# Hybrid two-branch convolution block with RMS norms and gated feed-forward layer

A Trainium2 kernel in Tile, and a series of changes to it. Each change is traced through the code, then its result is given.

The kernel projects 1040 tokens through `w_in` into a short-convolution branch and a 31-tap gated branch, applies `w_out`, and adds the normalised result to `x`. Each float32 operand of the large products is split into a high and a low float32r part, and `mm3` forms a product from three matmuls accumulated in PSUM. The gate, up and down products use a seven-product block scheme whose intermediate tiles pass through DRAM tensors `gd`, while `a_side` prepares operands `LEAD = 2` steps ahead of the matmuls. Dependencies between engines and the reuse of pool slots follow each tile's recorded accesses. Apart from the final `leave4` calls, the feed-forward part runs under `tc.manual_schedule()`, so the order of its lines also fixes which transfer waits behind which on `nc.sync`.

## The inputs

The reference program's inputs, by name, type and shape:

~~~text
x: float32 [1, 1024, 1024]
meta_tokens: float32 [16, 1024]
pre_mix_norm: float32 [1, 1024]
w_in: float32 [1, 1024, 2560]
conv_a_w: float32 [1, 3, 512]
conv_b_w: float32 [1, 31, 512]
conv_b_bias: float32 [1, 512]
ln_b_gain: float32 [1, 512]
ln_b_bias: float32 [1, 512]
w_out: float32 [1, 1024, 1024]
post_mix_norm: float32 [1, 1024]
pre_ffn_norm: float32 [1, 1024]
w_gate: float32 [1, 1024, 2816]
w_up: float32 [1, 1024, 2816]
w_down: float32 [1, 2816, 1024]
post_ffn_norm: float32 [1, 1024]
~~~

## The kernel

This version passes the check below.

~~~python
from contextlib import ExitStack
import concourse.bass as bass
import concourse.tile as tile
from concourse import mybir
from concourse.masks import make_identity
from concourse._compat import with_exitstack
F32 = mybir.dt.float32
F32R = mybir.dt.float32r
I32 = mybir.dt.int32
AF = mybir.ActivationFunctionType
ALU = mybir.AluOpType
PSUM = bass.MemoryType.PSUM
P = 128
D = 1024
SEQ = 1024
META = 16
PAD = 4
TT = PAD + META + SEQ
T3 = TT // 3
CA = 3
CB = 31
TC = SEQ + CA - 1
C3 = TC // 3
G0 = CB - 1 - META - PAD
DFF = 2816
KD = D // P
NF = DFF // P
NP = NF // 2
HALF = SEQ // 2
RMS_EPS = 1e-6
LN_EPS = 1e-5
MAGIC = 1597463007.0
RSCALE = -1.0 / 8192.0
LOW = 2000
HEAD = (1, 6, 7, 7)
O_MIX = 0
O_CA = O_MIX + KD
O_CB = O_CA + 4 * CA
O_CBB = O_CB + 4 * CB
O_LG = O_CBB + 4
O_LB = O_LG + 4
NPAR = O_LB + 4
@with_exitstack
def hybrid_block(ctx: ExitStack, tc: tile.TileContext, xT, x, w_in, w_out, w_gate, w_up, w_down, par, g_post, g_ffn, g_out, out):
    nc = tc.nc
    const = ctx.enter_context(tc.tile_pool(name="const", bufs=1))
    dram = ctx.enter_context(tc.tile_pool(name="dram", bufs=1, space=bass.MemoryType.DRAM))
    wp = ctx.enter_context(tc.tile_pool(name="wp", bufs=3))
    xg = ctx.enter_context(tc.tile_pool(name="xg", bufs=8))
    sm = ctx.enter_context(tc.tile_pool(name="sm", bufs=2))
    tp = ctx.enter_context(tc.tile_pool(name="tp", bufs=5))
    pa = ExitStack()
    aux = pa.enter_context(tc.tile_pool(name="aux", bufs=2, space=PSUM))
    ident = const.tile([P, P], F32, name="ident")
    make_identity(nc, ident)
    pw = aux.tile([P, 512], F32, tag="a", name="warm")
    for i in range(12):
        nc.tensor.matmul(pw[:, :P], ident, ident, start=True, stop=True)
    ones = const.tile([P, P], F32, name="ones")
    nc.vector.memset(ones, 1.0 / 512.0)
    pr = const.tile([P, NPAR], F32, name="pr")
    def big(name, dt=F32R, pool=None):
        return (pool or xg).tile([P, 2 * TT if pool is None else 4 * HALF], dt, tag="x", name=name)
    def blocks(t):
        return t[:, : 4 * HALF].rearrange("p (a b) -> p a b", a=4)
    def load_unit(src, name):
        ws = wp.tile([P, D], F32, tag="ws", name=f"ws_{name}", bufs=3)
        nc.sync.dma_start(ws, src)
        return ws
    def split_unit(ws, name, eng=None):
        wh = wp.tile([P, D], F32R, tag="wh", name=f"wh_{name}")
        wl = wp.tile([P, D], F32R, tag="wl", name=f"wl_{name}")
        nc.scalar.copy(wh, ws)
        (eng or nc.gpsimd).tensor_tensor(wl, ws, wh.bitcast(F32), op=ALU.subtract)
        return wh, wl
    def unit(src, name, eng=None):
        return split_unit(load_unit(src, name), name, eng)
    def mm3(o, lh, ll, rh, rl, start, stop, again=False):
        nc.tensor.matmul(o, lh, rh, start=start, stop=False, skip_group_check=again)
        nc.tensor.matmul(o, lh, rl, start=False, stop=False, skip_group_check=again)
        nc.tensor.matmul(o, ll, rh, start=False, stop=stop, skip_group_check=again)
    def rsqrt_n(ss, inv_n, eps, n, name, more=None):
        v = sm.tile([P, 16], F32, tag="v", name=f"v_{name}")
        b = sm.tile([P, 16], I32, tag="b", name=f"b_{name}")
        s = sm.tile([P, 16], F32, tag="s", name=f"s_{name}")
        t = sm.tile([P, 16], F32, tag="tt", name=f"t_{name}")
        v, b, s, t = v[:, :n], b[:, :n], s[:, :n], t[:, :n]
        nc.vector.tensor_scalar(v, ss, inv_n, eps, op0=ALU.mult, op1=ALU.add)
        if more is not None:
            nc.vector.tensor_scalar(v, more, inv_n, v, op0=ALU.mult, op1=ALU.add)
        nc.vector.tensor_scalar(b, v.bitcast(I32), 1, None, op0=ALU.logical_shift_right)
        nc.vector.tensor_scalar(s.bitcast(I32), b, -1.0, MAGIC, op0=ALU.mult, op1=ALU.add)
        for k in (3.0, 12.0, 768.0):
            if n == 1:
                nc.vector.tensor_scalar(t, s, v, s, op0=ALU.mult, op1=ALU.mult)
            else:
                nc.vector.tensor_tensor(t, s, s, op=ALU.mult)
                nc.vector.tensor_tensor(t, t, v, op=ALU.mult)
            nc.vector.scalar_tensor_tensor(s, t, k, s, op0=ALU.subtract, op1=ALU.mult)
        return s
    p1 = ExitStack()
    ya = ExitStack()
    yap = ya.enter_context(tc.tile_pool(name="yap", bufs=8, side="right"))
    gp = p1.enter_context(tc.tile_pool(name="gp", bufs=4))
    ct = p1.enter_context(tc.tile_pool(name="ct", bufs=2))
    ps1 = p1.enter_context(tc.tile_pool(name="ps1", bufs=2, space=PSUM))
    def units_in(m):
        return w_in[m]
    M_B, M_C, M_H, M_V, M_G = 0, 4, 8, 12, 16
    nc.scalar.dma_start(pr, par)
    xhb = [big(f"xh{j}").rearrange("p (a b) -> p a b", a=2) for j in range(4)]
    xlb = [big(f"xl{j}").rearrange("p (a b) -> p a b", a=2) for j in range(4)]
    for t in xhb + xlb:
        nc.gpsimd.memset(t[:, :, :PAD].bitcast(F32), 0.0)
    xh = [xhb[k // 2][:, k % 2, :] for k in range(KD)]
    xl = [xlb[k // 2][:, k % 2, :] for k in range(KD)]
    def load_x(k):
        t = tp.tile([P, TT], F32, tag="t", name=f"xs{k}")[:, PAD:]
        nc.sync.dma_start(t, xT[k])
        return t
    w0 = {}
    for n in ("g0", "v0"):
        w0[n] = [wp.tile([P, D], dt, tag=tag, name=f"{tag}_in_{n}", bufs=3) for dt, tag in ((F32, "ws"), (F32R, "wh"), (F32R, "wl"))]
    def load_w0(n, m, c):
        nc.sync.dma_start(w0[n][0][:, c], units_in(m)[:, c])
    def split_w0(n, c):
        ws, wh, wl = w0[n]
        nc.scalar.copy(wh[:, c], ws[:, c])
        nc.vector.tensor_tensor(wl[:, c], ws[:, c], wh[:, c].bitcast(F32), op=ALU.subtract)
    sa = [gp.tile([P, G0 + TT], F32, tag="g", name=f"sa{j}")[:, G0 + PAD :] for j in range(2)]
    def split_x(k):
        h, l, t = xh[k][:, PAD:], xl[k][:, PAD:], xs[k]
        g = pr[:, O_MIX + k : O_MIX + k + 1]
        nc.scalar.activation(h, t, AF.Copy, scale=g)
        nc.vector.scalar_tensor_tensor(l, t, g, h.bitcast(F32), op0=ALU.mult, op1=ALU.subtract)
    def square_x(k):
        t = xs[k]
        if k < 2:
            nc.scalar.activation(sa[k], t, AF.Square)
        else:
            nc.scalar.activation(t, t, AF.Square)
            j = int(k in (3, 5))
            (nc.vector, nc.gpsimd)[j].tensor_tensor(sa[j], sa[j], t, op=ALU.add)
    xs = {}
    cut = [slice(0, 2 * P), slice(2 * P, D)]
    for j in range(2):
        load_w0("g0", M_G, cut[j])
        xs[j] = load_x(j)
        load_w0("v0", M_V, cut[j])
    for k in range(2, KD):
        xs[k] = load_x(k)
    for j in range(2):
        split_w0("g0", cut[j])
        split_x(j)
        split_w0("v0", cut[j])
    for k in range(KD):
        if k >= 2:
            split_x(k)
        square_x(k)
    wg0, wv0 = w0["g0"][1:], w0["v0"][1:]
    pg0 = ps1.tile([P, 3, 512], F32, tag="p", name="p_g0")
    pv0 = ps1.tile([P, 3, 512], F32, tag="p", name="p_v0")
    def mm_k(p, w, k, t0, n, parts):
        ks = slice(k * P, (k + 1) * P)
        for j in range(parts):
            ts_ = slice(t0 + j * n, t0 + (j + 1) * n)
            mm3(p[:, j, :n], w[0][:, ks], w[1][:, ks], xh[k][:, ts_], xl[k][:, ts_], k == 0, k == KD - 1)
    for k in range(KD):
        mm_k(pg0, wg0, k, 0, T3, 3)
        mm_k(pv0, wv0, k, 0, T3, 3)
    NT = SEQ // P
    ss = aux.tile([P, 512], F32, tag="a", name="ss_x")
    nc.vector.tensor_tensor(sa[0], sa[0], sa[1], op=ALU.add)
    for i in range(NT + 1):
        c = slice(META + i * P, META + (i + 1) * P) if i < NT else slice(0, META)
        nc.tensor.matmul(ss[: c.stop - c.start, i : i + 1], sa[0][:, c], ones[:, :1], start=True, stop=True)
    sx = sm.tile([P, 16], F32, tag="sx", name="sx")
    nc.gpsimd.memset(sx, 1.0)
    nc.vector.tensor_copy(sx[:, :NT], ss[:, :NT])
    nc.vector.tensor_copy(sx[:META, NT : NT + 1], ss[:META, NT : NT + 1])
    rx = rsqrt_n(sx[:, : NT + 1], 512.0 / D, RMS_EPS, NT + 1, "x")
    rB = gp.tile([P, TT], F32, tag="rB", name="rB", bufs=1)
    nc.gpsimd.memset(rB[:, :PAD], 0.0)
    for i0, i1 in ((NT, NT + 1), (0, 4), (4, 8)):
        pb = aux.tile([P, 512], F32, tag="a", name=f"pb_x{i0}")
        for i in range(i0, i1):
            n = P if i < NT else META
            nc.tensor.transpose(pb[:, (i - i0) * P : (i - i0) * P + n], rx[:n, i : i + 1].broadcast_to([n, P]), ident[:n, :n])
        n = META if i0 == NT else 512
        o = PAD if i0 == NT else PAD + META + i0 * P
        nc.scalar.activation(rB[:, o : o + n], pb[:, :n], AF.Copy, scale=RSCALE)
    r2 = gp.tile([P, TT], F32, tag="r2", name="r2", bufs=1)
    nc.gpsimd.tensor_tensor(r2, rB, rB, op=ALU.mult)
    rB3 = rB.rearrange("p (a b) -> p a b", a=3)
    gpad = []
    def glu(a, pgt, pvt, first):
        sg = tp.tile([P, TT], F32, tag="t", name=f"sg{a}")
        sg3 = sg.rearrange("p (a b) -> p a b", a=3)
        if first:
            nc.scalar.copy(sg3, pgt[:, :, :T3])
            vs = tp.tile([P, TT], F32, tag="t", name=f"vs{a}")
            nc.scalar.copy(vs.rearrange("p (a b) -> p a b", a=3), pvt()[:, :, :T3])
            nc.vector.tensor_tensor(sg, sg, rB, op=ALU.mult)
        else:
            nc.vector.tensor_tensor(sg3, pgt[:, :, :T3], rB3, op=ALU.mult)
        nc.scalar.activation(sg, sg, AF.Sigmoid)
        nc.gpsimd.tensor_tensor(sg, sg, rB, op=ALU.mult)
        gt = gp.tile([P, G0 + TT], F32, tag="g", name=f"g{a}")
        nc.gpsimd.memset(gt[:, :G0], 0.0)
        if first:
            nc.vector.tensor_tensor(gt[:, G0:], vs, sg, op=ALU.mult)
        else:
            nc.vector.tensor_tensor(gt[:, G0:].rearrange("p (a b) -> p a b", a=3), pvt()[:, :, :T3], sg3, op=ALU.mult)
        gpad.append(gt)
    z = [gp.tile([P, SEQ], F32, tag="z", name=f"z{a}") for a in range(4)]
    wb = lambda a, j: pr[:, O_CB + a * CB + j : O_CB + a * CB + j + 1]
    def conv_head(a):
        nc.scalar.activation(z[a], gpad[a][:, 0:SEQ], AF.Identity, scale=wb(a, 0), bias=pr[:, O_CBB + a : O_CBB + a + 1])
        for j in range(1, HEAD[a]):
            t = ct.tile([P, SEQ], F32, tag="ct", name=f"ct{a}{j}")
            nc.scalar.activation(t, gpad[a][:, j : j + SEQ], AF.Copy, scale=wb(a, j))
            nc.gpsimd.tensor_tensor(z[a], z[a], t, op=ALU.add)
    def conv_tail(pieces, psum=True):
        if psum:
            acc = [aux.tile([P, 512], F32, tag="a", name=f"acc{a}{hf}") for a, hf in pieces]
        else:
            acc = [z[a][:, hf * HALF : (hf + 1) * HALF] for a, hf in pieces]
        first = min(HEAD[a] for a, hf in pieces)
        for j in range(first, CB):
            for (a, hf), p in zip(pieces, acc):
                if j < HEAD[a]:
                    continue
                o = z[a][:, hf * HALF : (hf + 1) * HALF]
                s = gpad[a][:, hf * HALF + j : hf * HALF + j + HALF]
                nc.vector.scalar_tensor_tensor(o if j == CB - 1 else p, s, wb(a, j), o if j == HEAD[a] else p, op0=ALU.mult, op1=ALU.add)
    yh, yl = [None] * 8, [None] * 8
    yb = {}
    def chunk_sum(t, src):
        nc.vector.tensor_tensor(t, src(0), src(1), op=ALU.add)
        nc.vector.tensor_tensor(t, t, src(2), op=ALU.add)
        nc.vector.tensor_tensor(t, t, src(3), op=ALU.add)
        return t
    def spread(col, name):
        pb = aux.tile([P, 512], F32, tag="a", name=f"pb_{name}")
        for i in range(4):
            nc.tensor.transpose(pb[:, i * P : (i + 1) * P], col[:, i : i + 1].broadcast_to([P, P]), ident)
        return pb
    def layer_norm(hf):
        hs = slice(hf * HALF, (hf + 1) * HALF)
        zs = chunk_sum(ct.tile([P, SEQ], F32, tag="ct", name=f"zs{hf}")[:, :HALF], lambda a: z[a][:, hs])
        pm = aux.tile([P, 512], F32, tag="a", name=f"pm{hf}")
        nc.tensor.matmul(pm, ones, zs, start=True, stop=True)
        sq = [ct.tile([P, SEQ], F32, tag="ct", name=f"sq{hf}{i}") for i in range(2)]
        for a in range(4):
            nc.vector.tensor_tensor(z[a][:, hs], z[a][:, hs], pm, op=ALU.subtract)
            nc.scalar.activation(sq[a // 2][:, (a % 2) * HALF : (a % 2 + 1) * HALF], z[a][:, hs], AF.Square)
        vs = chunk_sum(sq[0][:, :HALF], lambda a: sq[a // 2][:, (a % 2) * HALF : (a % 2 + 1) * HALF])
        pst = aux.tile([P, 512], F32, tag="a", name=f"pst{hf}")
        for i in range(4):
            nc.tensor.matmul(pst[:, i : i + 1], vs[:, i * P : (i + 1) * P], ones[:, :1], start=True, stop=True)
        var = sm.tile([P, 16], F32, tag="var", name=f"var{hf}")
        nc.vector.tensor_copy(var[:, :4], pst[:, :4])
        r = rsqrt_n(var[:, :4], 1.0, LN_EPS, 4, f"ln{hf}")
        pv = spread(r, f"r{hf}")
        for a in range(4):
            if yh[4 + a] is None:
                if a % 2 == 0:
                    for j in "hl":
                        yb[j] = big(f"yb{j}{a}")[:, : 2 * SEQ].rearrange("p (a b) -> p a b", a=2)
                yh[4 + a] = yb["h"][:, a % 2, :]
                yl[4 + a] = yb["l"][:, a % 2, :]
            zz = z[a][:, hs]
            nc.vector.scalar_tensor_tensor(zz, zz, RSCALE, pv, op0=ALU.mult, op1=ALU.mult)
            nc.scalar.activation(zz, zz, AF.Silu, scale=pr[:, O_LG + a : O_LG + a + 1], bias=pr[:, O_LB + a : O_LB + a + 1])
            nc.scalar.copy(yh[4 + a][:, hs], zz)
            nc.vector.tensor_tensor(yl[4 + a][:, hs], zz, yh[4 + a][:, hs].bitcast(F32), op=ALU.subtract)
    def later():
        return tc.high_priority(offset=-LOW)
    glu(0, pg0, lambda: pv0, True)
    with later():
        conv_head(0)
    def proj(m, name, t0, n, parts):
        w = unit(units_in(m), name)
        p = ps1.tile([P, 3, 512], F32, tag="p", name=f"p_{name}")
        for k in range(KD):
            mm_k(p, w, k, t0, n, parts)
        return p
    def background(a):
        with later():
            conv_head(a)
            if a == 1:
                conv_tail([(0, 0), (0, 1)])
            elif a == 2:
                conv_tail([(1, 0), (2, 0)])
            elif a == 3:
                conv_tail([(3, 0), (1, 1)])
    for a in range(1, 4):
        pgt = proj(M_G + a, f"in_g{a}", 0, T3, 3)
        glu(a, pgt, lambda: proj(M_V + a, f"in_v{a}", 0, T3, 3), False)
        background(a)
    T0 = PAD + META
    rC = r2[:, T0 - CA + 1 :]
    rS = rB[:, T0:]
    for a in range(4):
        pc = proj(M_C + a, f"in_c{a}", T0 - CA + 1, C3, 3)
        cs = tp.tile([P, TT], F32, tag="t", name=f"cs{a}")[:, :TC]
        cs3 = cs.rearrange("p (a b) -> p a b", a=3)
        nc.scalar.copy(cs3, pc[:, :, :C3])
        nc.gpsimd.tensor_tensor(cs, cs, rC, op=ALU.mult)
        ph = proj(M_H + a, f"in_h{a}", T0 - CA + 1, C3, 3)
        nc.vector.tensor_tensor(cs3, ph[:, :, :C3], cs3, op=ALU.mult)
        wa = lambda j: pr[:, O_CA + a * CA + j : O_CA + a * CA + j + 1]
        cv = tp.tile([P, TT], F32, tag="t", name=f"cv{a}")[:, :SEQ]
        nc.scalar.activation(cv, cs[:, 0:SEQ], AF.Copy, scale=wa(0))
        for j in range(1, CA):
            u = tp.tile([P, TT], F32, tag="t", name=f"u{a}{j}")[:, :SEQ]
            nc.scalar.activation(u, cs[:, j : j + SEQ], AF.Copy, scale=wa(j))
            nc.gpsimd.tensor_tensor(cv, cv, u, op=ALU.add)
        nc.gpsimd.tensor_tensor(cv, cv, rS, op=ALU.mult)
        pb = proj(M_B + a, f"in_b{a}", T0, HALF, 2)
        cv2 = cv.rearrange("p (a b) -> p a b", a=2)
        nc.vector.tensor_tensor(cv2, pb[:, 0:2, :], cv2, op=ALU.mult)
        h = yap.tile([P, SEQ], F32R, tag="y", name=f"yh{a}")
        l = yap.tile([P, SEQ], F32R, tag="y", name=f"yl{a}")
        nc.scalar.copy(h, cv)
        nc.vector.tensor_tensor(l, cv, h.bitcast(F32), op=ALU.subtract)
        yh[a], yl[a] = h, l
        if a == 1:
            layer_norm(0)
            with later():
                conv_tail([(2, 1), (3, 1)], psum=False)
    gB = {}
    for name, src in (("post", g_post), ("ffn", g_ffn)):
        t = tp.tile([P, TT], F32, tag="t", name=f"gB_{name}")[:, :D]
        nc.scalar.dma_start(t, src.broadcast_to([P, D]))
        nc.scalar.mul(t, t, RSCALE)
        gB[name] = t
    layer_norm(1)
    p1.close()
    bp = ctx.enter_context(tc.tile_pool(name="bp", bufs=2))
    p2 = ExitStack()
    hp = p2.enter_context(tc.tile_pool(name="hp", bufs=4))
    ps2 = pa.enter_context(tc.tile_pool(name="ps2", bufs=6, space=PSUM))
    jp = ya.enter_context(tc.tile_pool(name="jp", bufs=2))
    hd = [dram.tile([P, D], F32, tag=f"hd{i}", name=f"hd{i}") for i in range(KD)]
    def leave_psum(i, p):
        jk = jp.tile([P, D], F32, tag="jk", name=f"jk{i}")
        s1 = sm.tile([P, 16], F32, tag="s1", name=f"s1_{i}", bufs=3)
        for q in range(2):
            d = slice(q * 512, (q + 1) * 512)
            sq = jp.tile([P, 512], F32, tag="sq", name=f"sq{i}{q}")
            nc.scalar.activation(sq, p[q], AF.Square, accum_out=s1[:, q : q + 1])
            nc.vector.tensor_tensor(jk[:, d], p[q], gB["post"][:, d], op=ALU.mult)
        return jk, s1
    def post_mix(i, jk, s1):
        h = hp.tile([P, D], F32, tag="h", name=f"h{i}")
        nc.sync.dma_start(h, x[i * P : (i + 1) * P, :])
        r1 = rsqrt_n(s1[:, 0:1], 1.0 / D, RMS_EPS, 1, f"pm{i}", s1[:, 1:2])
        nc.vector.scalar_tensor_tensor(h, jk, r1, h, op0=ALU.mult, op1=ALU.add)
        nc.sync.dma_start(hd[i], h)
        return h
    raw = {}
    def ffn_norm(i, h):
        n = tp.tile([P, TT], F32, tag="t", name=f"hn{i}")[:, :D]
        s2 = sm.tile([P, 16], F32, tag="s2", name=f"s2_{i}")
        nc.scalar.activation(n, h, AF.Square, accum_out=s2[:, 0:1])
        r2 = rsqrt_n(s2[:, 0:1], 1.0 / D, RMS_EPS, 1, f"pf{i}")
        nc.vector.scalar_tensor_tensor(n, h, r2, gB["ffn"], op0=ALU.mult, op1=ALU.mult)
        return n
    def residual_x(i):
        h = hp.tile([P, D], F32, tag="h", name=f"h{i}")
        nc.sync.dma_start(h, x[i * P : (i + 1) * P, :])
        return h
    def norm_two(grp, left, hs):
        v = sm.tile([P, 16], F32, tag="s2", name="late1")
        for q, i in enumerate(grp):
            nc.vector.tensor_tensor(v[:, q : q + 1], left[i][1][:, 0:1], left[i][1][:, 1:2], op=ALU.add)
        r = rsqrt_n(v[:, :2], 1.0 / D, RMS_EPS, 2, "pml")
        v2 = sm.tile([P, 16], F32, tag="s2", name="late2")
        n = {}
        for q, i in enumerate(grp):
            nc.vector.scalar_tensor_tensor(hs[i], left[i][0], r[:, q : q + 1], hs[i], op0=ALU.mult, op1=ALU.add)
            n[i] = tp.tile([P, TT], F32, tag="t", name=f"hn{i}")[:, :D]
            nc.scalar.activation(n[i], hs[i], AF.Square, accum_out=v2[:, q : q + 1])
            nc.sync.dma_start(hd[i], hs[i])
        r = rsqrt_n(v2[:, :2], 1.0 / D, RMS_EPS, 2, "pfl")
        for q, i in enumerate(grp):
            nc.vector.scalar_tensor_tensor(n[i], hs[i], r[:, q : q + 1], gB["ffn"], op0=ALU.mult, op1=ALU.mult)
        return n
    def turn(i, n):
        c = slice((i % 4) * P, (i % 4 + 1) * P)
        for q in range(2):
            pt = aux.tile([P, 512], F32, tag="a", name=f"pt{i}_{q}")
            for k in range(4):
                nc.tensor.transpose(pt[:, k * P : (k + 1) * P], n[:, (4 * q + k) * P : (4 * q + k + 1) * P], ident)
            p4 = pt.rearrange("p (a b) -> p a b", a=4)
            nc.scalar.copy(raw[q, i // 4][:, :, c], p4)
            if (q, i // 4) == (0, 0):
                nc.vector.tensor_copy(B11[0][:, :, c], p4)
                nc.vector.tensor_tensor(B11[1][:, :, c], p4, B11[0][:, :, c].bitcast(F32), op=ALU.subtract)
    B11 = [blocks(big(f"B11{j}", pool=bp)) for j in "hl"]
    for q, t in ((0, 0), (1, 1), (0, 1), (1, 0)):
        raw[q, t] = blocks(big(f"raw{q}{t}", F32))
    for grp in ((0, 1, 2), (3, 4, 5), (6, 7)):
        pm = {i: [ps2.tile([P, 512], F32, tag="p", name=f"po{i}{q}") for q in range(2)] for i in grp}
        for k in range(KD):
            w = unit(w_out[k], f"o{grp[0]}_{k}")
            for i in grp:
                c = slice(i * P, (i + 1) * P)
                for q in range(2):
                    d = slice(q * 512, (q + 1) * 512)
                    mm3(pm[i][q], yh[k][:, c], yl[k][:, c], w[0][:, d], w[1][:, d], k == 0, k == KD - 1)
        left = {i: leave_psum(i, pm[i]) for i in grp}
        if grp[-1] < KD - 1:
            for i in grp:
                turn(i, ffn_norm(i, post_mix(i, *left[i])))
    st = psf = None
    def bank(name):
        return (psf or ps2).tile([P, 512], F32, tag="p", name=name)
    def piece(name):
        return st.tile([P, 512], F32, tag="s", name=name)
    def add(o, a, b, eng=None):
        (eng or nc.vector).tensor_tensor(o, a, b, op=ALU.add)
    def sub(o, a, b, eng=None):
        (eng or nc.vector).tensor_tensor(o, a, b, op=ALU.subtract)
    def mul(o, a, b, eng=None):
        (eng or nc.vector).tensor_tensor(o, a, b, op=ALU.mult)
    n_ops = [0]
    def operand(src, name):
        t = wp.tile([P, 2, 512], F32R, tag=("wh", "wl")[n_ops[0] % 2], name=f"op_{name}")
        n_ops[0] += 1
        nc.scalar.copy(t[:, 0, :], src)
        sub(t[:, 1, :], src, t[:, 0, :].bitcast(F32))
        return t
    def split_big(src, name, pools):
        o = [blocks(big(f"{name}{j}", pool=p)) for j, p in zip("hl", pools)]
        for h in range(2):
            s = slice(2 * h, 2 * h + 2)
            nc.scalar.copy(o[0][:, s, :], src[:, s, :])
            sub(o[1][:, s, :], src[:, s, :], o[0][:, s, :].bitcast(F32))
        return o
    def halves(f, o, a, b):
        for h in range(2):
            s = slice(2 * h, 2 * h + 2)
            f(o[:, s, :], a[:, s, :], b[:, s, :])
    names = ("A11", "A12", "A22", "S1", "S2", "S3", "S4")
    gd = {n: [dram.tile([P, 512], F32, tag=f"gd{n}_{j}", name=f"gd{n}_{j}") for j in range(NP)] for n in names}
    class Pair:
        def __init__(self, j):
            self.j, self.u, self.pb, self.v = j, {}, {}, {}
            if j >= 2:
                for i in range(2):
                    self.load(i)
        def load(self, i):
            j = self.j
            for m, src in enumerate((w_gate, w_up)):
                if (m + i) % 2 if j >= 2 else i == 1 or (m, j) == (0, 0):
                    t = tp.tile([P, TT], F32, tag="t", name=f"u{j}{m}{i}")[:, :D]
                else:
                    t = wp.tile([P, D], F32, tag="ws", name=f"u{j}{m}{i}")
                nc.sync.dma_start(t, src[i * NP + j])
                self.u[m, i] = t
        def a_side(self, n, m):
            a11, a12 = self.u[m, 0][:, :512], self.u[m, 0][:, 512:]
            if n not in (1, 2):
                a21, a22 = self.u[m, 1][:, :512], self.u[m, 1][:, 512:]
            if n == 1:
                s = a11
            elif n == 6:
                s1 = self.v["S1", m] = piece(f"S1{self.j}{m}")
                add(s1, a21, a22)
                sub(a21, a11, a21)
                sub(a11, s1, a11)
                s = a11
            elif n == 2:
                s = a12
            elif n == 5:
                s = self.v["S1", m]
            elif n == 7:
                s = a21
            elif n == 3:
                sub(a12, a12, a11)
                s = a12
            else:
                s = a22
            return operand(s, f"{n}_{self.j}{m}")
        def product(self, n, ops):
            where = {1: "x1", 2: "x1", 6: "y1", 5: "y2", 7: "x2", 4: "x2", 3: "y3"}[n]
            for m in range(2):
                if n not in (2, 4):
                    self.pb[where, m] = bank(f"{where}{self.j}{m}")
                p = self.pb[where, m]
                for k in range(4):
                    ks = slice(k * P, (k + 1) * P)
                    mm3(p, ops[m][:, 0, ks], ops[m][:, 1, ks], X[n][0][:, k, :], X[n][1][:, k, :], n not in (2, 4) and k == 0, k == 3, n in (2, 4))
            return lambda: [self.leave(n, m, self.pb[where, m]) for m in range(2)]
        def leave(self, n, m, p):
            v, j = self.v, self.j
            if n == 1:
                v["U2", m] = piece(f"U2{j}{m}")
                nc.scalar.copy(v["U2", m], p)
            elif n == 6:
                add(v["U2", m], p, v["U2", m])
            elif n == 2:
                if m == 0:
                    v["G11"] = piece(f"G11{j}")
                    nc.scalar.activation(v["G11"], p, AF.Silu)
                else:
                    mul(v["G11"], p, v["G11"])
                    self.store("A11", v["G11"])
            elif n == 5:
                v["U4", m] = piece(f"U4{j}{m}")
                add(v["U4", m], p, v["U2", m])
            elif n == 7:
                v["C22", m] = piece(f"C22{j}{m}")
                add(v["C22", m], p, v["U4", m])
                self.glu("C22", m)
            elif n == 3:
                add(v["U4", m], p, v["U4", m])
                self.glu("U4", m)
            else:
                add(v["U2", m], p, v["U2", m])
                self.glu("U2", m)
                if m == 1:
                    self.sums()
        def glu(self, c, m):
            v = self.v
            if m == 0:
                nc.scalar.activation(v[c, 0], v[c, 0], AF.Silu)
            else:
                mul(v[c, 0], v[c, 0], v[c, 1], nc.gpsimd)
        def store(self, name, t):
            nc.sync.dma_start(gd[name][self.j], t)
        def sums(self):
            v = self.v
            g11, g12, g21, g22 = v["G11"], v["U2", 0], v["U4", 0], v["C22", 0]
            self.store("A12", g12)
            self.store("A22", g22)
            s1 = piece(f"GS1{self.j}")
            add(s1, g21, g22, nc.gpsimd)
            self.store("S1", s1)
            sub(g21, g11, g21, nc.gpsimd)
            self.store("S3", g21)
            s2 = piece(f"GS2{self.j}")
            sub(s2, s1, g11, nc.gpsimd)
            self.store("S2", s2)
            s4 = piece(f"GS4{self.j}")
            sub(s4, g12, s2, nc.gpsimd)
            self.store("S4", s4)
    X = {1: B11}
    r11, r21, r12, r22 = raw[0, 0], raw[1, 0], raw[0, 1], raw[1, 1]
    def tsums(i):
        c = slice(i * P, (i + 1) * P)
        sub(r11[:, :, c], r12[:, :, c], r11[:, :, c])
        sub(T2r[:, :, c], r22[:, :, c], r11[:, :, c])
    def split_lo(o, src):
        for h in range(2):
            s = slice(2 * h, 2 * h + 2)
            sub(o[1][:, s, :], src[:, s, :], o[0][:, s, :].bitcast(F32))
    def pair(name, pools):
        return [blocks(big(f"{name}{j}", pool=p)) for j, p in zip("hl", pools)]
    def copy_hi(o, src):
        for h in range(2):
            s = slice(2 * h, 2 * h + 2)
            nc.scalar.copy(o[0][:, s, :], src[:, s, :])
    order = [(j, n) for n in (1, 2) for j in range(2)] + [(j, n) for j in range(2) for n in (6, 5, 7, 3, 4)]
    order += [(j, n) for j in range(2, NP) for n in (1, 6, 2, 5, 7, 3, 4)]
    pairs = {}
    def a_side(s):
        if s >= len(order):
            return
        j, n = order[s]
        if j + 1 < NP and (n == 1 and j >= 2 or n == 6 and j == 1):
            pairs[j + 1] = Pair(j + 1)
        made[s] = [pairs[j].a_side(n, m) for m in range(2)]
    made = {}
    LEAD = 2
    order_ = ExitStack()
    order_.enter_context(tc.manual_schedule())
    late_h = {i: residual_x(i) for i in grp}
    pairs = {0: Pair(0), 1: Pair(1)}
    pairs[0].load(0)
    pairs[1].load(0)
    a_side(0)
    late = norm_two(grp, left, late_h)
    pairs[0].load(1)
    del late_h, left
    ya.close()
    p2.close()
    rp = ctx.enter_context(tc.tile_pool(name="rp", bufs=5, side="right", reuse_waits="tile"))
    st = ctx.enter_context(tc.tile_pool(name="st", bufs=13, reuse_waits="tile"))
    psf = None
    X[2] = pair("B21", (None, None))
    copy_hi(X[2], r21)
    for h in range(2):
        sub(X[2][1][:, 2 * h : 2 * h + 2, :], r21[:, 2 * h : 2 * h + 2, :], X[2][0][:, 2 * h : 2 * h + 2, :].bitcast(F32), nc.gpsimd)
    T2r = blocks(big("T2r", F32))
    a_side(1)
    tsums(0)
    tsums(1)
    last = None
    def t2():
        X[6] = pair("T2", (rp, rp))
        copy_hi(X[6], T2r)
        split_lo(X[6], T2r)
    def t1():
        X[5] = pair("T1", (None, rp))
        copy_hi(X[5], r11)
        split_lo(X[5], r11)
    def t3():
        halves(sub, r12, r22, r12)
        X[7] = pair("T3", (rp, rp))
        copy_hi(X[7], r12)
        split_lo(X[7], r12)
    def b22():
        X[3] = pair("B22", (None, None))
        copy_hi(X[3], r22)
        split_lo(X[3], r22)
    def t4():
        halves(sub, r21, r21, T2r)
        X[4] = pair("T4", (None, None))
        copy_hi(X[4], r21)
        split_lo(X[4], r21)
    extra = {1: t2, 2: t1, 3: t3, 4: b22, 5: t4}
    for s, (j, n) in enumerate(order):
        if s == 2:
            pa.close()
            psf = ctx.enter_context(tc.tile_pool(name="psf", bufs=8, space=PSUM, reuse_waits="tile"))
        done = pairs[j].product(n, made.pop(s))
        if s < 2:
            turn(6 + s, late.pop(6 + s))
            tsums(2 + s)
        if last:
            last()
        if s == 2:
            pairs[1].load(1)
        if s in extra:
            extra[s]()
        a_side(s + LEAD)
        last = done
    gO = tp.tile([P, TT], F32, tag="t", name="gB_out")[:, :D]
    nc.scalar.dma_start(gO, g_out.broadcast_to([P, D]))
    nc.scalar.mul(gO, gO, RSCALE)
    hold = {n: blocks(big(n, F32, p)) for n, p in (("E1", rp), ("E5", rp), ("D11", None), ("D22", None))}
    E1, E5, D11, D22 = (hold[n] for n in ("E1", "E5", "D11", "D22"))
    QX = [bank(f"qx{i}") for i in range(4)]
    QY = [bank(f"qy{i}") for i in range(4)]
    ssq = [[sm.tile([P, 16], F32, tag="sp", name=f"sp{t}{dh}", bufs=4) for dh in range(2)] for t in range(2)]
    def squares(i, dh, src):
        jk = piece(f"jo{i}{dh}")
        nc.scalar.activation(jk, src, AF.Square, accum_out=ssq[i // 4][dh][:, i % 4 : i % 4 + 1])
    hr = {}
    def residual(ti):
        hr[ti] = tp.tile([P, TT], F32, tag="t", name=f"hr{ti}")[:, :D]
        nc.sync.dma_start(hr[ti], hd[ti])
    def scale(ti, r, parts, q, both=False):
        y, dq = parts[q], slice(q * 512, (q + 1) * 512)
        if q == 1 and not both:
            nc.scalar.activation(y, y, AF.Copy, scale=r)
            add(y, y, hr[ti][:, dq], nc.gpsimd)
        else:
            nc.vector.scalar_tensor_tensor(y, y, r, hr[ti][:, dq], op0=ALU.mult, op1=ALU.add)
        return lambda eng: eng.dma_start(out[ti * P : (ti + 1) * P, dq], y)
    work, made, loads = [], {}, {}
    def down(n, an, bside, banks, begin, leave, held=2):
        for j in range(NP - held):
            work.append([n, j, an, bside, [(banks[i], i, j, begin and j == 0, False, not begin, None) for i in range(4)]])
        for j in range(NP - held, NP - 1):
            work.append([n, j, an, bside, []])
        work.append([n, NP - 1, an, bside, [(banks[i], i, j, False, j == NP - 1, not begin, leave) for i in range(4) for j in range(NP - held, NP)]])
    def load(s):
        if s < len(work):
            n, j, an = work[s][:3]
            if s < 3:
                loads[s] = wp.tile([P, D], F32, tag="ws", name=f"a{n}_{j}")[:, :512]
            elif s < 6:
                loads[s] = tp.tile([P, TT], F32, tag="t", name=f"a{n}_{j}")[:, :512]
            else:
                loads[s] = piece(f"a{n}_{j}")
            nc.sync.dma_start(loads[s], gd[an][j])
    ready = {}
    def bsum(s):
        if s < len(work):
            ready[s] = work[s][3](work[s][1])
    def sides(s):
        bsum(s + 1)
        if s < len(work):
            n, j, an = work[s][:3]
            made[n, j] = operand(loads.pop(s), f"da{n}_{j}"), operand(ready.pop(s), f"db{n}_{j}")
    AHEAD = 6
    def run():
        bsum(0)
        for s in range(LEAD):
            sides(s)
        last()
        todo = []
        for s, (n, _, _, _, mms) in enumerate(work):
            for bank_, i, j, b, e, again, leave in mms:
                c = slice(i * P, (i + 1) * P)
                oa, ob = made[n, j]
                mm3(bank_, oa[:, 0, c], oa[:, 1, c], ob[:, 0, :], ob[:, 1, :], b, e, again)
                if e:
                    todo.append(lambda f=leave, i=i, b=bank_: f(i, b))
            load(s + AHEAD)
            sides(s + LEAD)
            if n == 3 and s % NP == 0:
                for ti in range(4):
                    residual(ti)
            if mms and not mms[-1][4]:
                for f in todo[:2]:
                    f()
                todo = todo[2:] + after
                after.clear()
        order_.close()
        for f in todo:
            f()
    after = []
    g0, g1 = gO[:, :512], gO[:, 512:]
    def in_place(f, o, a, b):
        def made(j):
            f(wd[j][o], wd[j][a], wd[j][b])
            return wd[j][o]
        return made
    def leave5(i, p):
        nc.scalar.copy(E5[:, i, :], p)
    def leave1(i, p):
        nc.scalar.copy(E1[:, i, :], p)
    def leave2(i, p):
        squares(i, 0, p)
        mul(D11[:, i, :], p, g0)
    def leave6(i, p):
        add(E1[:, i, :], p, E1[:, i, :])
        sub(E5[:, i, :], E1[:, i, :], E5[:, i, :], nc.gpsimd)
    def leave7(i, p):
        t = D22[:, i, :]
        add(t, p, E1[:, i, :])
        squares(4 + i, 1, t)
        mul(t, t, g1, nc.gpsimd)
    def finish3():
        tot = sm.tile([P, 16], F32, tag="tot", name="tot0")
        add(tot[:, :4], ssq[0][0][:, :4], ssq[0][1][:, :4])
        r = rsqrt_n(tot[:, :4], 1.0 / D, RMS_EPS, 4, "out0")
        def one(ti):
            parts = (D11[:, ti, :], E1[:, ti, :])
            st_ = [scale(ti, r[:, ti : ti + 1], parts, q) for q in range(2)]
            after.append(lambda: [f(nc.sync) for f in st_] + [residual(4 + ti)])
        return [lambda ti=ti: one(ti) for ti in range(4)]
    def leave3(i, p):
        t = E1[:, i, :]
        add(t, p, t)
        squares(i, 1, t)
        mul(t, t, g1, nc.gpsimd)
        if i == 3:
            after.append(lambda: after.extend(finish3()))
    def leave4(i, p):
        t = E5[:, i, :]
        add(t, p, t)
        squares(4 + i, 0, t)
        mul(t, t, g0, nc.gpsimd)
        if i < 2:
            return
        c = slice(0, 3) if i == 2 else slice(3, 4)
        a, b = (ssq[1][dh][:, c] for dh in range(2))
        if i == 2:
            tot = sm.tile([P, 16], F32, tag="tot", name="tot1")
            add(tot[:, :3], a, b)
            a, b = tot[:, :3], None
        r = rsqrt_n(a, 1.0 / D, RMS_EPS, c.stop - c.start, f"out{4 + i}", b)
        for k in range(c.start, c.stop):
            for q in range(2):
                scale(4 + k, r[:, k - c.start : k - c.start + 1], (E5[:, k, :], D22[:, k, :]), q, k == 3)(nc.sync)
    down(1, "A11", lambda j: wd[j][0], QX, True, leave1)
    down(5, "S1", in_place(sub, 0, 1, 0), QY, True, leave5)
    down(2, "A12", lambda j: wd[j][2], QX, False, leave2)
    down(6, "S2", in_place(sub, 0, 3, 0), QY, False, leave6)
    down(7, "S3", in_place(sub, 1, 3, 1), QX, True, leave7)
    down(3, "S4", lambda j: wd[j][3], QY, True, leave3)
    down(4, "A22", in_place(lambda o, a, b: sub(o, a, b, nc.gpsimd), 2, 2, 0), QX, False, leave4, 3)
    wd = []
    for j in range(NP):
        t = big(f"wd{j}", F32, {0: bp, 1: bp, 2: rp, 3: rp, 10: rp}.get(j))[:, : 2 * D].rearrange("p (a b) -> p a b", a=4)
        nc.sync.dma_start(t, w_down[j].rearrange("p a (b c) -> p (a b) c", b=2))
        wd.append([t[:, i, :] for i in range(4)])
        if j in (1, 3, 5):
            load(j - 1)
            load(j)
    run()
_OUT = (1, SEQ, D)
def kernel(**inputs):
    import numpy as np
    import concourse.bacc as bacc
    from concourse.bass_utils import run_bass_kernel_spmd
    a = {k: np.asarray(v) for k, v in inputs.items()}
    def cols(v, n):
        v = v.reshape(-1, n, P)
        return np.transpose(v, (2, 1, 0)).reshape(P, -1)
    x = a["x"][0]
    tokens = np.concatenate([a["meta_tokens"], x], axis=0)
    par = np.concatenate(
        [
            cols(a["pre_mix_norm"], KD),
            cols(a["conv_a_w"][0], 4),
            cols(a["conv_b_w"][0], 4),
            cols(a["conv_b_bias"], 4),
            cols(a["ln_b_gain"], 4),
            cols(a["ln_b_bias"], 4),
        ],
        axis=1,
    )
    def units(w, n):
        return w.reshape(KD, P, n, P).transpose(2, 1, 0, 3).reshape(n, P, D)
    arrays = {
        "xT": np.ascontiguousarray(tokens.T).reshape(KD, P, META + SEQ),
        "x_tok": x,
        "w_in_u": units(a["w_in"][0], 20),
        "w_out_u": a["w_out"][0].reshape(KD, P, D),
        "w_gate_u": units(a["w_gate"][0], NF),
        "w_up_u": units(a["w_up"][0], NF),
        "w_down_u": a["w_down"][0].reshape(2, NP, P, D).transpose(1, 2, 0, 3),
        "par": par,
        "g_post": a["post_mix_norm"],
        "g_ffn": a["pre_ffn_norm"],
        "g_out": a["post_ffn_norm"],
    }
    arrays = {k: np.ascontiguousarray(v) for k, v in arrays.items()}
    nc = bacc.Bacc("TRN2", target_bir_lowering=False, num_devices=1)
    args = [nc.dram_tensor(k, v.shape, mybir.dt.from_np(v.dtype), kind="ExternalInput").ap() for k, v in arrays.items()]
    args.append(nc.dram_tensor("out", (SEQ, D), F32, kind="ExternalOutput").ap())
    with tile.TileContext(nc, schedule_with_timeline_sim=True) as tc:
        hybrid_block(tc, *args)
    r = run_bass_kernel_spmd(nc, [arrays], core_ids=[0])
    return r.results[0]["out"].reshape(_OUT)
~~~

## The check

Each version is built for the chip and then run in the instruction-level simulator with its race detector on. The run must end, and the outputs must be finite and agree with the reference within bounds. A version can fail by a data race (a PSUM bank conflict among them), a semaphore race, a deadlock, NaN or inf, wrong values, a read of memory that it has not written, or a refusal by the build. The simulator fills memory that was never written with NaN and refuses most reads of bytes that still belong to an earlier tile. Tile gives a tile its slot at its first write; tiles of one tag take their slots in the order in which the code first writes them, while other ready work may be reordered; a deadlock over slots is found when the kernel is built.

## Change 1, to the kernel above

~~~diff
--- before.py
+++ after.py
@@ -757,18 +757,10 @@
         add(t, p, t)
         squares(4 + i, 0, t)
         mul(t, t, g0, nc.gpsimd)
-        if i < 2:
-            return
-        c = slice(0, 3) if i == 2 else slice(3, 4)
-        a, b = (ssq[1][dh][:, c] for dh in range(2))
-        if i == 2:
-            tot = sm.tile([P, 16], F32, tag="tot", name="tot1")
-            add(tot[:, :3], a, b)
-            a, b = tot[:, :3], None
-        r = rsqrt_n(a, 1.0 / D, RMS_EPS, c.stop - c.start, f"out{4 + i}", b)
-        for k in range(c.start, c.stop):
-            for q in range(2):
-                scale(4 + k, r[:, k - c.start : k - c.start + 1], (E5[:, k, :], D22[:, k, :]), q, k == 3)(nc.sync)
+        a, b = (ssq[1][dh][:, i : i + 1] for dh in range(2))
+        r = rsqrt_n(a, 1.0 / D, RMS_EPS, 1, f"out{4 + i}", b)
+        for q in range(2):
+            scale(4 + i, r, (t, D22[:, i, :]), q, i == 3)(nc.sync)
     down(1, "A11", lambda j: wd[j][0], QX, True, leave1)
     down(5, "S1", in_place(sub, 0, 1, 0), QY, True, leave5)
     down(2, "A12", lambda j: wd[j][2], QX, False, leave2)
~~~

The change makes `leave4` normalise and store each of the last four token tiles separately, with its own one-column `rsqrt_n`, where three were handled together. Two things are to be checked: whether both columns `ssq[1][dh][:, i : i + 1]` are complete when `rsqrt_n` reads them, and whether each `r`, in a two-slot tag of `sm`, keeps its bytes until both of its `scale` calls have read it.

Column `i` of `ssq[1][1]` is written by `squares(4 + i, 1, t)` in `leave7(i)`, because `(4 + i) // 4` is 1 and `(4 + i) % 4` is `i`. Product 7 stands before products 3 and 4 in `work`, and its four `leave7` calls are drained two per step in the first two steps of product 3. Column `i` of `ssq[1][0]` is written by `squares(4 + i, 0, t)` in the same `leave4` call, ahead of `rsqrt_n`. Both are tracked ScalarE writes, so the VectorE reads wait for them, and no unwritten column is touched.

Each `r` is a tile of tag "s" with two slots. Its `scale` readers are one VectorE call for `q == 0` and one call for `q == 1`, on ScalarE for `i < 3` and on VectorE for `i == 3`. A slot passes on after every access of its tile, so a third `r` waits for both readers of the first. Those readers need `hr[4 + i]`, `t` and `D22`, all produced by earlier lines. Every wait points backwards, and each `r` keeps its bytes.

Verdict: it passes the check.

Result: the version passed the check.

## Change 2, on top of change 1

~~~diff
--- before.py
+++ after.py
@@ -570,7 +570,7 @@
         if s >= len(order):
             return
         j, n = order[s]
-        if j + 1 < NP and (n == 1 and j >= 2 or n == 6 and j == 1):
+        if n == 1 and 2 <= j + 1 < NP and j:
             pairs[j + 1] = Pair(j + 1)
         made[s] = [pairs[j].a_side(n, m) for m in range(2)]
     made = {}
~~~

The change creates `Pair(2)`, and issues its four loads, in `a_side` for pair 1's product 1 rather than its product 6. Two things are to be checked: whether the "ws" and "t" slots those loads take are released without needing anything queued behind them, and whether `pairs[1].load(1)`, issued later at `s == 2`, still delivers its tiles for pair 1's product 6.

`Pair(2)` loads `u200` into "ws", `u210` and `u201` into "t", and `u211` into "ws". When `a_side(1)` runs, `u010`, `u100` and `u110` fill the three "ws" slots. The "t" loads can take the slots of `hn6` and `hn7` after the turns at `s` 0 and 1. `u010` is last read for pair 0's product 3, prepared at `s == 5` from tiles loaded earlier, so `u200` gets its slot. `u211` needs a second one, from `u100` or `u110`. Both are last read by pair 1's product 3, `sub(a12, a12, a11)`, prepared at `s == 10`.

`pairs[1].load(1)` at `s == 2` is issued on `nc.sync` behind `u211`. Under `tc.manual_schedule()` a transfer whose slot is missing holds up everything written after it on its engine, so `u101` and `u111` stay behind it. Product 6 of pair 1 needs them for `add(s1, a21, a22)`, and product 3 reads the `a11` that product 6 writes. Hence `u211` waits for `u100` or `u110`, these wait for product 3, that waits for product 6, and product 6 waits for transfers queued behind `u211`.

Verdict: it deadlocks.

Result: the version deadlocked.

~~~text
DeadlockException: Deadlock detected!
Tile u211_3319 (needed by I-3320, InstDMACopy from kernel.py::461) is waiting for a slot of tag 'ws' of pool 'wp' (bufs=3); all of that tag's slots are held by u100_3237, u110_3239, u200_3313.
If the tiles on a line above must be live at the same time, raise bufs= for their tag or give some of them another tag.
  line 821, in kernel: with tile.TileContext(nc, schedule_with_timeline_sim=True) as tc:
~~~

## Change 3, to the kernel above

~~~diff
--- before.py
+++ after.py
@@ -570,7 +570,7 @@
         if s >= len(order):
             return
         j, n = order[s]
-        if j + 1 < NP and (n == 1 and j >= 2 or n == 6 and j == 1):
+        if n == 1 and 2 <= j + 1 < NP and j:
             pairs[j + 1] = Pair(j + 1)
         made[s] = [pairs[j].a_side(n, m) for m in range(2)]
     made = {}
~~~

The change rewrites the condition in `a_side` so that `Pair(2)` is constructed at step `(1, 1)`, ahead of the product loop, instead of at step `(1, 6)`. Two things are to be checked: whether slots of `wp` and `tp` held by pairs 0 and 1 can be freed for `Pair(2)` at that point, and whether the `nc.sync` transfers issued after its loads can proceed in time for their readers.

At `a_side(1)` the "ws" tag of `wp` holds `u010`, `u100` and `u110`, three tiles in three slots. The "t" tag of `tp` holds `u000`, `hn6`, `hn7`, `u001` and `u011`, five in five. `Pair(2)` asks for two of each. `turn` at `s` 0 and 1 finishes `hn6` and `hn7`, which covers `u210` and `u201`. For "ws", pair 0 is fully loaded and its product 3, prepared at `s == 5`, ends `u010`, which covers `u200`. The slot for `u211` must come from pair 1, whose `u100` and `u110` are read until product 3.

Behind `u211` on `nc.sync` stand `u101` and `u111`, issued by `pairs[1].load(1)` at `s == 2`. Under `tc.manual_schedule()` a transfer whose slot is missing holds up everything written after it on its engine, so neither starts. Their first reader is pair 1's product 6, prepared at `s == 7`, with `add(s1, a21, a22)`. That product also rewrites `a11`, which product 3 reads in `sub(a12, a12, a11)`. Product 6 waits for `u101`, `u101` for `u211`, `u211` for the end of product 3's reads, and product 3 for product 6, so the slots never move.

Verdict: it deadlocks.

Result: the version deadlocked.

~~~text
DeadlockException: Deadlock detected!
Tile u211_3319 (needed by I-3320, InstDMACopy from kernel.py::461) is waiting for a slot of tag 'ws' of pool 'wp' (bufs=3); all of that tag's slots are held by u100_3237, u110_3239, u200_3313.
If the tiles on a line above must be live at the same time, raise bufs= for their tag or give some of them another tag.
  line 829, in kernel: with tile.TileContext(nc, schedule_with_timeline_sim=True) as tc:
~~~

## Change 4, on top of change 1

This one passes the check and is taken as given; some later changes start from it.

~~~diff
--- before.py
+++ after.py
@@ -628,7 +628,7 @@
             psf = ctx.enter_context(tc.tile_pool(name="psf", bufs=8, space=PSUM, reuse_waits="tile"))
         done = pairs[j].product(n, made.pop(s))
         if s < 2:
-            turn(6 + s, late.pop(6 + s))
+            turn(6 + s, late[6 + s])
             tsums(2 + s)
         if last:
             last()
~~~

## Change 5, on top of change 1

~~~diff
--- before.py
+++ after.py
@@ -581,10 +581,10 @@
     pairs = {0: Pair(0), 1: Pair(1)}
     pairs[0].load(0)
     pairs[1].load(0)
+    pairs[0].load(1)
     a_side(0)
     late = norm_two(grp, left, late_h)
-    pairs[0].load(1)
-    del late_h, left
+    pairs[1].load(1)
     ya.close()
     p2.close()
     rp = ctx.enter_context(tc.tile_pool(name="rp", bufs=5, side="right", reuse_waits="tile"))
~~~

The change moves `pairs[0].load(1)` ahead of `a_side(0)`, adds a `pairs[1].load(1)` after `norm_two` while keeping the one at `s == 2`, and drops the `del`. Two things are to be checked: whether the five "t" slots suffice for the loaded units, `gB["ffn"]`, `hn6` and `hn7` during `norm_two`, and whether both calls of `pairs[1].load(1)` obtain slots that earlier tiles have released.

`pairs[0].load(0)` puts `u000` in "t", and the moved `pairs[0].load(1)` now puts `u001` and `u011` there before `norm_two`. `gB["ffn"]` makes four, and `hn6` takes the fifth slot at its `Square`. The `Square` that first writes `hn7` needs a sixth. `gB["ffn"]` and `hn6` are next used by the final `scalar_tensor_tensor` calls, which need `rsqrt_n(v2[:, :2], ...)`, and column 1 of `v2` comes from that same `Square`. The remaining reads of `u000`, `u001` and `u011` belong to later `a_side` calls. Under `tc.manual_schedule()` ScalarE and VectorE issue their instructions in the order of the lines, so these reads stand behind the blocked `Square` or the waiting `rsqrt_n`. No slot comes free.

Both `pairs[1].load(1)` calls write "t" tiles later in the tag's order than `hn7`, so neither is served first. The extra call would itself only fill tiles that the call at `s == 2` replaces in `self.u` unread, and the missing `del` leaves Python names that are not accesses. The build stops at `hn7`, ahead of both loads.

Verdict: it deadlocks.

Result: the version deadlocked.

~~~text
DeadlockException: Deadlock detected!
Tile hn7_3276 (needed by I-3277, InstActivation from kernel.py::384) is waiting for a slot of tag 't' of pool 'tp' (bufs=5); all of that tag's slots are held by gB_ffn_2157, hn6_3272, u000_3233, u001_3241, u011_3243.
If the tiles on a line above must be live at the same time, raise bufs= for their tag or give some of them another tag.
  line 821, in kernel: with tile.TileContext(nc, schedule_with_timeline_sim=True) as tc:
~~~

## Change 6, on top of change 4

~~~diff
--- before.py
+++ after.py
@@ -454,7 +454,7 @@
         def load(self, i):
             j = self.j
             for m, src in enumerate((w_gate, w_up)):
-                if (m + i) % 2 if j >= 2 else i == 1 or (m, j) == (0, 0):
+                if (m + i + (j < 2)) % 2 or (i, j) == (1, 1):
                     t = tp.tile([P, TT], F32, tag="t", name=f"u{j}{m}{i}")[:, :D]
                 else:
                     t = wp.tile([P, D], F32, tag="ws", name=f"u{j}{m}{i}")
~~~

The change alters the tag choice in `Pair.load` for the first two pairs, moving `u001` from "t" to "ws" and `u100` from "ws" to "t". Two things are to be checked: whether `u000`, `u100`, `gB["ffn"]`, `hn6` and `hn7` fit the five "t" slots through `norm_two`, and whether slots of both tags are free when `Pair(2)` loads at pair 1's product 6.

For `j < 2` the new condition gives "t" to `u000`, `u011`, `u100`, `u101` and `u111`, and "ws" to `u010`, `u110` and `u001`. Before `norm_two` only the two `load(0)` calls have run, so "t" holds `u000`, `u100` and `gB["ffn"]`; `gB["post"]` was last read in `leave_psum`. `hn6` and `hn7` take slots four and five. The last read of `gB["ffn"]` closes `norm_two`, so `u011` of the following `pairs[0].load(1)` takes that slot, while `u001` is the third "ws" tile. After the turns, `u101` and `u111` take the slots of `hn6` and `hn7`.

`Pair(2)` is built in `a_side(9)`, called at `s == 7`, and needs two slots of each tag. Pair 0's product 3, prepared at `s == 5`, ends `u000` and `u010`. Its product 4, prepared at `s == 6`, ends `u011` and `u001`. That frees two "t" and two "ws" slots from reads issued earlier, none of which depends on the new transfers. `u200` and `u211` fit "ws", and `u210` and `u201` fit "t". From pair 2 on, the condition picks the tags it picked before.

Verdict: it passes the check.

Result: the version passed the check.

## Change 7, on top of change 1

~~~diff
--- before.py
+++ after.py
@@ -454,7 +454,7 @@
         def load(self, i):
             j = self.j
             for m, src in enumerate((w_gate, w_up)):
-                if (m + i) % 2 if j >= 2 else i == 1 or (m, j) == (0, 0):
+                if (m + i + (j < 2)) % 2 or (i, j) == (1, 1):
                     t = tp.tile([P, TT], F32, tag="t", name=f"u{j}{m}{i}")[:, :D]
                 else:
                     t = wp.tile([P, D], F32, tag="ws", name=f"u{j}{m}{i}")
@@ -581,9 +581,9 @@
     pairs = {0: Pair(0), 1: Pair(1)}
     pairs[0].load(0)
     pairs[1].load(0)
+    pairs[0].load(1)
     a_side(0)
     late = norm_two(grp, left, late_h)
-    pairs[0].load(1)
     del late_h, left
     ya.close()
     p2.close()
~~~

The change swaps the tags of `u001` and `u100` in `Pair.load` and issues `pairs[0].load(1)` before `a_side(0)` and `norm_two`. Two things are to be checked: whether the three "ws" slots hold `u010`, `u110` and `u001` until their last reads, and whether `hn6` and `hn7` each find a "t" slot while `u000`, `u100`, `u011` and `gB["ffn"]` are live.

The new condition sends `u010`, `u110` and `u001` to "ws". They are last read for pair 0's product 3, pair 1's product 3 and pair 0's product 4. The next "ws" request in the code is `Pair(2)` at pair 1's product 6, so the three slots hold these three tiles through `norm_two`.

In "t" the loads before `norm_two` now leave `u000`, `u100` and `u011`, and `gB["ffn"]` is the fourth tile. `hn6` takes the fifth slot when its `Square` writes it. The `Square` of `hn7` then has none. `gB["ffn"]` and `hn6` are still wanted by the closing `scalar_tensor_tensor` calls, which use `r` from `rsqrt_n(v2[:, :2], ...)`. Column 1 of `v2` is the `accum_out` of the `Square` that cannot start. `u000`, `u100` and `u011` have further reads in later `a_side` calls, whose ScalarE copies and VectorE sums are queued behind that `Square` and that `rsqrt_n` on in-order engines. `hn7` waits for one of five tiles, and each of the five waits for work that follows `hn7`.

Verdict: it deadlocks.

Result: the version deadlocked.

~~~text
DeadlockException: Deadlock detected!
Tile hn7_3276 (needed by I-3277, InstActivation from kernel.py::384) is waiting for a slot of tag 't' of pool 'tp' (bufs=5); all of that tag's slots are held by gB_ffn_2157, hn6_3272, u000_3233, u011_3243, u100_3237.
If the tiles on a line above must be live at the same time, raise bufs= for their tag or give some of them another tag.
  line 821, in kernel: with tile.TileContext(nc, schedule_with_timeline_sim=True) as tc:
~~~

## Change 8, on top of change 4

~~~diff
--- before.py
+++ after.py
@@ -454,7 +454,7 @@
         def load(self, i):
             j = self.j
             for m, src in enumerate((w_gate, w_up)):
-                if (m + i) % 2 if j >= 2 else i == 1 or (m, j) == (0, 0):
+                if (m + i + (j < 2)) % 2 or (i, j) == (1, 1):
                     t = tp.tile([P, TT], F32, tag="t", name=f"u{j}{m}{i}")[:, :D]
                 else:
                     t = wp.tile([P, D], F32, tag="ws", name=f"u{j}{m}{i}")
@@ -581,10 +581,9 @@
     pairs = {0: Pair(0), 1: Pair(1)}
     pairs[0].load(0)
     pairs[1].load(0)
+    pairs[0].load(1)
     a_side(0)
     late = norm_two(grp, left, late_h)
-    pairs[0].load(1)
-    del late_h, left
     ya.close()
     p2.close()
     rp = ctx.enter_context(tc.tile_pool(name="rp", bufs=5, side="right", reuse_waits="tile"))
~~~

The change swaps the tags of `u001` and `u100`, issues `pairs[0].load(1)` before `norm_two`, and removes the `del` of `late_h` and `left`. Two things are to be checked: whether the "t" tiles live during `norm_two`, with `u011` now among them, fit five slots, and whether tiles still named by `late_h` and `left` are released when `ya.close()` and `p2.close()` free their pools.

`pairs[0].load(0)` and `pairs[1].load(0)` place `u000` and `u100` in "t", and the earlier `pairs[0].load(1)` adds `u011`; `u001` goes to "ws". With `gB["ffn"]` four of five slots are taken when `norm_two` starts, and `hn6` fills the fifth. The `Square` that first writes `hn7` needs another. It also produces column 1 of `v2`, which `rsqrt_n(v2[:, :2], ...)` reads before the closing `scalar_tensor_tensor` calls can use `hn6` and `gB["ffn"]`. The remaining reads of `u000`, `u100` and `u011` are in `a_side` calls that follow `norm_two`, on ScalarE and VectorE queues that are held at the `Square` and the `rsqrt_n`. All five holders depend on `hn7`, and `hn7` depends on one of them.

`late_h` and `left` name tiles of `hp`, `jp` and `sm`. Release depends on recorded accesses, so dropping the `del` prolongs none of them. The last accesses of the `late_h` tiles are the same closing `scalar_tensor_tensor` calls, so the space freed by `ya.close()` and `p2.close()` is not what decides. The circle in "t" forms first, inside `norm_two`.

Verdict: it deadlocks.

Result: the version deadlocked.

~~~text
DeadlockException: Deadlock detected!
Tile hn7_3276 (needed by I-3277, InstActivation from kernel.py::384) is waiting for a slot of tag 't' of pool 'tp' (bufs=5); all of that tag's slots are held by gB_ffn_2157, hn6_3272, u000_3233, u011_3243, u100_3237.
If the tiles on a line above must be live at the same time, raise bufs= for their tag or give some of them another tag.
  line 820, in kernel: with tile.TileContext(nc, schedule_with_timeline_sim=True) as tc:
~~~
